# A change to a kernel

A Trainium2 kernel in raw Bass. Each change is traced through the code before it is run; then its result is given, and at the end why.

## The inputs

From the reference program:

~~~python
D_MODEL = 1024
BATCH = 1
SEQ = 512
DEPTH = 1
HEAD_DIM = 64
FOX_HEADS = 6
FOX_WIDTH = FOX_HEADS * HEAD_DIM
POOL_GROUPS = 4
POOL_GROUP_DIM = 64
POOL_WINDOWS = (2, 4, 8, 16)
POOL_WIDTH = POOL_GROUPS * POOL_GROUP_DIM
NSA_HEADS = 6
NSA_KV_HEADS = 2
NSA_REP = NSA_HEADS // NSA_KV_HEADS
NSA_WIDTH = NSA_HEADS * HEAD_DIM
KV_WIDTH = NSA_KV_HEADS * HEAD_DIM
N_BRANCH = 3
CMP_LEN = 32
CMP_STRIDE = 16
CMP_HIDDEN = 256
SEL_BLOCK = 64
SEL_TOPN = 16
WINDOW = 512
FORCE_SCORE = 1.0e4
Q_BLOCK = 128
MIX_WIDTH = FOX_WIDTH + POOL_WIDTH + NSA_WIDTH
IN_SPLITS = (FOX_WIDTH, FOX_WIDTH, FOX_WIDTH, FOX_HEADS, POOL_WIDTH, NSA_WIDTH,
             KV_WIDTH, KV_WIDTH, KV_WIDTH, KV_WIDTH, KV_WIDTH, KV_WIDTH, NSA_HEADS * N_BRANCH)
IN_WIDTH = 3 * FOX_WIDTH + FOX_HEADS + POOL_WIDTH + NSA_WIDTH + 6 * KV_WIDTH + NSA_HEADS * N_BRANCH
MEM_LEN = 256
MEM_HEADS = 4
MEM_HEAD_DIM = D_MODEL // MEM_HEADS
N_GROUPS = 4
EXPERTS_PER_GROUP = 4
FINE_TOP_K = 2
EXPERT_FF = 512
~~~

The reference program's inputs, by name, type and shape:

~~~text
x: float32 [1, 512, 1024]
mem: float32 [1, 256, 1024]
mix_norm_g: float32 [1, 1024]
w_in: float32 [1, 1024, 2584]
fox_forget_b: float32 [1, 6]
pool_w: float32 [1, 4, 64, 64]
pool_scale: float32 [1, 256]
cmp_pe_k: float32 [1, 32, 64]
cmp_pe_v: float32 [1, 32, 64]
cmp_w1_k: float32 [1, 2048, 256]
cmp_w2_k: float32 [1, 256, 64]
cmp_w1_v: float32 [1, 2048, 256]
cmp_w2_v: float32 [1, 256, 64]
nsa_gate_b: float32 [1, 18]
w_out: float32 [1, 1024, 1024]
xattn_norm_g: float32 [1, 1024]
mem_norm_g: float32 [1, 1024]
xattn_wq: float32 [1, 1024, 1024]
xattn_wk: float32 [1, 1024, 1024]
xattn_wv: float32 [1, 1024, 1024]
xattn_wo: float32 [1, 1024, 1024]
ffn_norm_g: float32 [1, 1024]
router_coarse_w: float32 [1, 1024, 4]
router_coarse_b: float32 [1, 4]
router_fine_w: float32 [1, 1024, 16]
router_fine_b: float32 [1, 16]
exp_w_gate: float32 [1, 16, 1024, 512]
exp_w_up: float32 [1, 16, 1024, 512]
exp_w_down: float32 [1, 16, 512, 1024]
final_norm_g: float32 [1024]
~~~

## The kernel

This version passes the check below. Parts that the changes do not touch are left out, as marked.

~~~python
import concourse.bass as bass
from concourse import mybir
from contextlib import ExitStack
F32 = mybir.dt.float32
F32R = mybir.dt.float32r
BF16 = mybir.dt.bfloat16
I32 = mybir.dt.int32
ALU = mybir.AluOpType
ACT = mybir.ActivationFunctionType
AX = mybir.AxisListType
P = 128
D = 1024
KD = D // P
T = 512
NT = T // P
DH = 64
FOX_H = 6
NSA_H = 6
NSA_G = 2
NSA_R = NSA_H // NSA_G
# ... lines 21 to 24 left out
KV_W = NSA_G * DH
SMALL_W = FOX_H + 3 * NSA_H
CMP_LEN, CMP_STRIDE = 32, 16
N_CMP = T // CMP_STRIDE - 1
CMP_PAD = 32
CMP_HID = 256
MEM = 256
MT = MEM // P
MEM_H = 4
# ... lines 34 to 40 left out
PIECE = 2048
RAW = 3
CPART = 1024
SPLIT = 2
MRAW, MSPLIT = 6, 3
# ... lines 46 to 52 stand in the diff
    names = ["fq", "fk", "fv", "ff", "pool", "nq", "kcm", "vcm", "ksl", "vsl", "kwn", "vwn", "gate"]
    widths = [FOX_W, FOX_W, FOX_W, FOX_H, POOL_W, NSA_W] + [KV_W] * 6 + [3 * NSA_H]
    at, out = 0, {}
# ... lines 56 to 59 left out
def build(nc, A, C, out):
    O = offsets()
    with ExitStack() as ctx:
# ... lines 63 to 71 left out
        with nc.sbuf_tensor("ahi", [P, KD, T], F32R) as ahi, nc.sbuf_tensor("alo", [P, KD, T], F32R) as alo:
# ... lines 73 to 78 left out
        with nc.sbuf_tensor("arena_r", [P, 15040], F32R) as arena_r:
            pass
        arena = sb("arena", [P, 15040])
        with nc.sbuf_tensor("cw_hi", [P, CPART], F32R) as cw_hi, nc.sbuf_tensor("cw_lo", [P, CPART], F32R) as cw_lo:
            pass
        gbc = sb("gbc", [P, D])
        tok = sb("tok", [P, 4, D])
        work = sb("work", [P, 2624])
        ident = sb("ident", [P, P])
# ... lines 88 to 95 left out
        wpool = sb("wpool", [P, 2, P])
# ... lines 97 to 107 left out
        KcA = sb("KcA", [P, NSA_G, CMP_PAD], F32R)
        KcB = sb("KcB", [P, NSA_G, CMP_PAD], F32R)
# ... lines 110 to 122 left out
        ps = [ctx.enter_context(nc.psum_tensor(f"ps{i}", [P, 512], F32)) for i in range(8)]
# ... lines 124 to 142 left out
        Vw, at = carve(at, NT, KV_W)
        Fb, _ = carve(vs_at, 16, NSA_G, N_CMP)
        Vc, at = carve(at, NSA_G, NSA_R * DH)
        Pc, at = carve(at, NT, NSA_H, CMP_PAD)
# ... lines 147 to 157 left out
        raw_r, _ = carve(0, 2, PIECE)
        raw_h, _ = carve(NT * D + KD * (T + MEM), 2, PIECE)
# ... lines 160 to 168 left out
        vwT = tok[:, 3, 0:T]
# ... lines 170 to 175 left out
        UW = T + 16
# ... lines 177 to 179 left out
        pooled = work[:, 3 * UW:3 * UW + 2 * T].rearrange("p (f t) -> p f t", f=2)
        identb, maskb, maskc, sut, ones = (bfc[:, P * b:P * (b + 1)] for b in range(5))
        invw, corr, pscale = pcon[:, :, 0:1], pcon[:, :, 1:17], pscale_t[:, :].unsqueeze(2)
        NB = NSA_G * N_CMP
        by_t = "p (h t) -> p h t"
        QA = arena_r[:, fox_end:fox_end + NSA_H * T].rearrange(by_t, t=T)
        KA = {b: arena_r[:, c:c + NSA_G * T].rearrange(by_t, t=T)
# ... lines 187 to 193 stand in the diff
        gsum = work[0:NB, 512:1024].rearrange("p (k n) -> p k n", k=2)
        memhi = mhi[:, :].rearrange("p (k t) -> p k t", k=KD)
        memlo = mlo[:, :].rearrange("p (k t) -> p k t", k=KD)
        xghi = mhi[:, 0:KD * CHUNK].rearrange("p (k t) -> p k t", k=KD)
        xglo = mlo[:, 0:KD * CHUNK].rearrange("p (k t) -> p k t", k=KD)
# ... lines 199 to 206 left out
        def cols(w, c0, n):
            return w[:, c0:c0 + n].rearrange("(k p) n -> p k n", p=P)
        win, wout = A["w_in"][0], A["w_out"][0]
# ... lines 210 to 212 left out
        KEY = {}
        def piece(key, loads, grps):
            KEY[key] = len(pieces)
            for kind, idx, c0, n, eng in grps:
                groups.append((len(pieces), kind, idx, c0, n, eng))
            pieces.append(loads)
        def two(key, w, c0, eng="act"):
            piece(key, [(0, cols(w, c0, 256))], [("F", f, f * P, P, eng) for f in range(2)])
        def pair(key, w, c0, c1, *eng):
            piece(key, [(0, cols(w, c0, P)), (P, cols(w, c1, P))],
                  [("F", f, f * P, P, eng[f] if eng else "act") for f in range(2)])
        piece("fv0", [(0, cols(win, O["fv"], 256))], [("T", t, 0, 256, "act") for t in range(NT)])
        pair("fq1", win, O["fq"] + 256, O["kcm"])
        pair("fk1", win, O["fk"] + 256, O["vcm"])
        two("fq0", win, O["fq"])
        two("fk0", win, O["fk"])
        two("nq0", win, O["nq"], "dve")
        pair("nq1", win, O["nq"] + 256, O["ksl"], "dve", "dve")
# ... lines 231 to 239 stand in the diff
        def quarter(key, w, b, tiles, eng):
            src = w[512 * (b % 2):512 * (b % 2 + 1), 512 * (b // 2):512 * (b // 2 + 1)]
            piece(key, [(0, src.rearrange("(k p) n -> p k n", p=P))],
# ... lines 243 to 253 left out
        ND = len(pieces)
# ... lines 255 to 258 left out
        ORDER = sorted(KEY, key=KEY.get)
        of_piece = [[g for g, x in enumerate(groups) if x[0] == n] for n in range(ND)]
# ... lines 261 to 298 left out
        def evacs(g, eng):
            return sum(x[5] == eng for x in groups[:g + 1])
        UN = []
# ... lines 302 to 305 left out
        LAG_T, LAG_V = 3, 5
# ... lines 307 to 355 left out
        PA = Phase("A", UN, 0)
# ... lines 357 to 361 left out
        grp_done = sem("grp_done")
        evac = {"act": sem("evac_act"), "dve": sem("evac_dve")}
        ident_in = sem("ident_in")
        const_in = sem("const_in")
        const2_in = sem("const2_in")
        small_in = sem("small_in")
        rows_in = sem("rows_in")
# ... lines 369 to 379 left out
        bf_done = sem("bf_done")
# ... lines 381 to 405 left out
        vwT_done = sem("vwT_done")
        vw_tp = sem("vw_tp")
# ... lines 408 to 411 left out
        kc_done = sem("kc_done")
        qk_hi = sem("qk_hi")
        qb_done = sem("qb_done")
        vc_done = sem("vc_done")
        pad_done = sem("pad_done")
        cs_done = sem("cs_done")
        csub_done = sem("csub_done")
        cexp_done = sem("cexp_done")
        pc_done = sem("pc_done")
        pooled_done = sem("pooled_done")
        mix_mm = sem("mix_mm")
        mix_hi = sem("mix_hi")
        mix_lo = sem("mix_lo")
# ... lines 425 to 473 left out
        def _(sp):
# ... lines 475 to 575 left out
            for t in range(NT):
                sp.wait_ge(h_done, N4 + t + 1)
                sp.dma_start(out_t[t], tok[:, t, :]).then_inc(out_done[t], 16)
# ... lines 579 to 581 left out
        def _(pool):
# ... lines 583 to 594 left out
            pool.dma_start(tri, C["tri"]).then_inc(const_in, 16)
            pool.dma_start(bias24[:, 0:FOX_H], A["fox_forget_b"].to_broadcast([P, FOX_H])).then_inc(const_in, 16)
            pool.dma_start(bias24[:, FOX_H:], A["nsa_gate_b"].to_broadcast([P, 3 * NSA_H])).then_inc(const_in, 16)
            for kv, c in enumerate("kv"):
                pool.dma_start(pe2[:, kv, :], A[f"pe_{c}"]).then_inc(const_in, 16)
            pool.dma_start(gf[:, :], A["ffn_norm_g"].rearrange("a (k p) -> p (a k)", p=P),
                           allow_slow_non_contiguous=True).then_inc(const_in, 16)
            pool.dma_start(bf_stage, C["bf"]).then_inc(const2_in, 16)
            pool.dma_start(pcon[:, :, :], C["pool"]).then_inc(const2_in, 16)
            pool.dma_start(pscale_t[:, :], A["pscale"]).then_inc(const2_in, 16)
            for kv, c in enumerate("kv"):
                pool.dma_start(w2[:, kv, :, :], A[f"cmp_w2_{c}"][0].rearrange("(k p) n -> p k n", p=P))\
                    .then_inc(const2_in, 16)
            pool.wait_ge(pad_done, 1)
            for g in range(4):
                lo = DH * (g % 2)
                pool.dma_start(wpool[lo:lo + DH, g // 2, lo:lo + DH], A["pool_w"][0, g]).then_inc(const2_in, 16)
            pool.dma_start(tabs[:, :], C["tabs"]).then_inc(const2_in, 16)
            pool.dma_start(rbias[:, 0:NGRP], A["router_coarse_b"].to_broadcast([P, NGRP])).then_inc(const2_in, 16)
            pool.dma_start(rbias[:, NGRP:], A["router_fine_b"].to_broadcast([P, NEXP])).then_inc(const2_in, 16)
            pool.wait_ge(h_done, NT)
            pool.memset(arena[64:P, 0:fox_end], 0.0).then_inc(rows_zero, 1)
# ... lines 617 to 636 stand in the diff
            for t in range(NT):
                pool.wait_ge(h3_out[t], 16)
            pool.wait_ge(xo_out, 16 * NT)
# ... lines 640 to 650 left out
            def add():
                pool.indirect_dma_start(xod, bass.IndirectOffsetOnAxis(ap=yidx[0:CHUNK, :], axis=0),
                                        tok[0:CHUNK, 2, :], None, compute_op=ALU.add).then_inc(y_out, 16)
# ... lines 654 to 691 left out
        def _(act):
# ... lines 693 to 698 left out
            act.dma_start(ident[:, :], C["ident"]).then_inc(ident_in, 16)
            g_x, g_m, g_f, g_o = (A[n] for n in ("xattn_norm_g", "mem_norm_g", "ffn_norm_g", "final_norm_g"))
            def split(n):
# ... lines 702 to 704 left out
                a.activation(whi[:, n % SPLIT, :], raw[:, n % RAW, :], ACT.Copy).then_inc(hi_done, 1)
            def split_expert(m, h=None):
                full, need = moe_full(m)
                act.wait_ge(full, need if h is None else 16 * h + need)
# ... lines 709 to 712 left out
                else:
                    free = m - MSPLIT + 1
                    act.wait_ge(used, free if h is None else RING * h + free)
                a.activation(moe_split(m)[0], moe_raw(m), ACT.Copy).then_inc(hi_done, 1)
            def square(q, src, dst=None):
                if NT <= q < N3:
                    act.wait_ge(ntp_done, 2 * (q - 1))
                a.activation(tok[:, 2 + q % 2, :] if dst is None else dst, src, ACT.Square, accum_out=stat[:, 0, q:q + 1]).then_inc(ss_done, 1)
            def norm_hi(q, dst, t):
                for b in range(2):
                    act.wait_ge(ntp_done, 2 * q + b + 1)
                    src = ps[4 + 2 * (q % 2) + b][:, :].rearrange("p (k t) -> p k t", k=4)
                    a.activation(dst[:, 4 * b:4 * b + 4, t * P:(t + 1) * P], src, ACT.Copy).then_inc(ntp_hi, 1)
            def part_hi(i):
# ... lines 727 to 730 left out
                a.activation(cw_hi[:, :], cw_raw, ACT.Copy).then_inc(cw_hi_done, 1)
            def heads_out(dst, h0, bank, scale, last_inc=True):
                a.activation(dst[0:64, h0, :], bank[0:64, :], ACT.Copy, scale=scale)
                return a.activation(dst[0:64, h0 + 1, :], bank[64:128, :], ACT.Copy, scale=scale)
# ... lines 735 to 741 stand in the diff
                    else:
                        h = (4 if key == "nq1" else 2 * idx) + e
                        ins = a.activation(QA[rows_, h, :], bank[rows_, :], ACT.Copy, scale=DH ** -0.5)
                return ins
            def compress_in(kv, bank):
# ... lines 747 to 750 left out
            def evacuate(n, only=range(NT)):
                key = ORDER[n]
                for g in of_piece[n]:
                    _, kind, idx, c0, w, eng = groups[g]
                    if idx not in only:
                        continue
                    if eng != "act" and (key, idx) not in HALVED:
                        continue
                    act.wait_ge(grp_done, g + 1)
                    b = ps[bank_of[g]]
                    if (key, idx) in HALVED:
                        halves_in(key, idx, b).then_inc(qk_hi, 1)
                        i = part_after.get((key, idx), NPART) + 1
                        if i < NPART:
                            part_hi(i)
                        continue
                    if key == "fq0":
                        ins = heads_out(Qf, 2 * idx, b, DH ** -0.5)
                    elif key == "fk0":
                        ins = heads_out(Kf, 2 * idx, b, 1.0)
                    elif key in ("fq1", "fk1"):
                        kv = key == "fk1"
                        if idx == 0:
                            ins = heads_out(Kf if kv else Qf, 4, b, 1.0 if kv else DH ** -0.5)
                        else:
                            ins = compress_in(int(kv), b)
                    elif key == "fv0":
                        ins = a.activation(Vf[:, idx, 0:256], b[:, 0:256], ACT.Copy)
                    elif key == "fv1":
                        a.activation(Vf[:, idx, 256:384], b[:, 0:P], ACT.Copy)
                        ins = a.activation(Vs[:, idx, :], b[:, P:2 * P], ACT.Copy)
                    elif key == "win":
                        ins = a.activation(vwT, b[:, :], ACT.Copy)
                    elif key[:2] == "mk":
                        ins = a.activation(KTm[:, 2 * int(key[2]) + idx, :], b[:, 0:MEM], ACT.Copy)
                    elif key[:2] == "mv":
                        c = 512 * (int(key[2]) // 2)
                        ins = a.activation(Vm[:, idx, c:c + 512], b[:, :], ACT.Copy)
                    else:
                        assert key[:2] == "xq"
                        ins = a.activation(QTx[:, 2 * int(key[2]) + idx, :], b[:, :], ACT.Copy,
                                           scale=(D // MEM_H) ** -0.5)
                    ins.then_inc(evac["act"], 1)
                    i = part_after.get((key, idx), NPART) + 1
                    if i < NPART:
                        part_hi(i)
            def split_after(n):
                if n + SPLIT < ND:
                    split(n + SPLIT)
                else:
                    split_expert(n + SPLIT - ND)
            def dense(n):
                evacuate(n)
                if n not in LATE_SPLITS:
                    split_after(n)
# ... lines 806 to 820 left out
            a.activation(wsm2[:, :, 0:SMALL_W], wsm[:, :, :], ACT.Copy).then_inc(sm_hi, 1)
            dense(1)
            act.wait_ge(f_done, 1)
            a.activation(blk[0][:, :, 0:NB], Fb.rearrange("p a b c -> p a (b c)"), ACT.Copy).then_inc(fhi_done, 1)
# ... lines 825 to 827 left out
            a.activation(blk[1][:, :, 0:NB], Fb.rearrange("p a b c -> p a (b c)"), ACT.Copy).then_inc(fhi_done, 1)
            act.wait_ge(scaled_done, 1)
            a.activation(wrt2[:, :, 0:ROUT_W], wrt[:, :, :], ACT.Copy).then_inc(sm_hi, 1)
            dense(3)
            act.wait_ge(z_done, 1)
            a.activation(zz[:, 2, :, :], zz[:, 1, :, :], ACT.Exp).then_inc(zexp_done, 1)
            act.wait_ge(zexp_done, 1)
            a.activation(zz[:, 3, :, 0:FOX_H], zz[:, 2, :, 0:FOX_H], ACT.Ln, bias=1.0).then_inc(zexp_done, 1)
            dense(4)
# ... lines 837 to 851 stand in the diff
                if key == "nq1":
                    act.wait_ge(qk_hi, 3)
                    for e in range(2):
                        src = QA[64 * e:64 * e + 64, :, :].bitcast(F32)
                        a.activation(qb[0][0:64, e:4:2, :], src[:, e:4:2, :], ACT.Copy).then_inc(qb_done, 1)
                        a.activation(qb[1][0:64, e, :], src[:, 4 + e, :], ACT.Copy).then_inc(qb_done, 1)
# ... lines 858 to 860 left out
                if key == "pool":
                    act.wait_ge(kv2_mm, 2)
                    act.wait_ge(pad_done, 1)
# ... lines 864 to 880 stand in the diff
                        s = ph.sidx[k]
                        nk = P * ph.units[k][3]
# ... lines 883 to 889 left out
                    if ph.has(u):
                        i, kind, h, nb = ph.units[u]
                        act.wait_ge(ph.tp_done, u + 1)
                        if kind == "c":
                            if i >= 2:
                                act.wait_ge(ph.pv_done, 9 * (i - 2) + 8)
                            dst, src = PTc[i % 2][h], ps[3 + u % 2][0:NSA_R * CMP_PAD, 0:P]
                        else:
                            s = ph.sidx[u]
                            if s >= len(PTr):
# ... lines 900 to 905 stand in the diff
                        act.wait_ge(ph.pv_done, j + 1)
                        fs, ts = ph.place(q)
                        src = ph.bank(q)[:, 0:P * (fs.stop - fs.start)].rearrange("p (k t) -> p k t", t=P)
                        a.activation(ahi[:, fs, ts], src, ACT.Copy).then_inc(ph.o_hi, 1)
# ... lines 910 to 912 left out
            act.dma_start(gbc[:, :], g_m.to_broadcast([P, D])).then_inc(gain_full, 16)
            dense(KEY["out0"])
            for t in range(MT):
                q = NM + t
                act.wait_ge(mem_in[t], 16)
                act.wait_ge(PA.pv_done, PA.njobs)
# ... lines 919 to 923 left out
            act.dma_start(gbc[:, :], g_x.to_broadcast([P, D])).then_inc(gain_full, 16)
            dense(KEY["out2"])
            dense(KEY["out3"])
            for t in range(NT):
                act.wait_ge(evac["dve"], evacs(of_piece[KEY["out3"]][t], "dve"))
# ... lines 929 to 934 left out
            act.dma_start(gbc[:, :], g_f.to_broadcast([P, D])).then_inc(gain_full, 16)
# ... lines 936 to 945 left out
            act.dma_start(h3d[T:T + P, :], tok[:, 0, :]).then_inc(zero_out, 16)
            act.dma_start(xod[T:T + P, :], tok[:, 0, :]).then_inc(zero_out, 16)
            def square_last(t):
                act.wait_ge(evac["dve"], evacs(of_piece[ND - 1][t], "dve"))
                square(N3 + t, X[:, t, :], H3[:, t, :])
            def router_out(b):
                act.wait_ge(route_mm, b + 1)
                a.activation(rT[:, 2 * P * b:2 * P * (b + 1)], ps[b][0:2 * ROUT_W, 0:2 * P], ACT.Copy).then_inc(rT_done, 1)
# ... lines 954 to 982 left out
            def y_out_half(b, n_used, bank=4):
                act.wait_ge(used, n_used)
                a.activation(tok[0:CHUNK, 2, 512 * b:512 * b + 512], ps[bank + b][0:CHUNK, :], ACT.Copy,
                             scale=yw[0:CHUNK, :]).then_inc(y_done, 1)
# ... lines 987 to 1034 left out
        def _(dve):
# ... lines 1036 to 1070 left out
            def norm_lo(q, dst, hi, t):
                for b in range(2):
# ... lines 1073 to 1075 left out
                    v.tensor_tensor(dst[sl], src, hi[sl].bitcast(F32), ALU.subtract).then_inc(ntp_lo, 1)
            def part_lo(i):
                dve.wait_ge(cw_hi_done, i + 1)
                v.tensor_tensor(cw_lo[:, :], cw_raw, cw_hi[:, :].bitcast(F32), ALU.subtract).then_inc(cw_lo_done, 1)
            def pool_tile(f, bank):
                v.tensor_copy(Ub[:, 16:UW], bank[:, :]).then_inc(evac["dve"], 1)
                dve.wait_ge(evac["dve"], evacs(of_piece[KEY["pool"]][f], "dve"))
# ... lines 1083 to 1094 left out
            def emit_rows(f, half_, s):
# ... lines 1096 to 1101 left out
                if half_:
                    ins.then_inc(pooled_done, 1)
                    dve.wait_ge(pooled_done, f + 1)
            def compress_blocks(kv):
                g_kcm = of_piece[KEY["fq1" if kv == 0 else "fk1"]][1]
                dve.wait_ge(evac["act"], evacs(g_kcm, "act"))
# ... lines 1108 to 1119 left out
            def compress_lo(kv):
                dve.wait_ge(fhi_done, kv + 1)
                v.tensor_tensor(blk[kv][:, :, 64:64 + NB], Fb.rearrange("p a b c -> p a (b c)"),
                                blk[kv][:, :, 0:NB].bitcast(F32), ALU.subtract).then_inc(flo_done, 1)
            def halves_lo(key, idx, bank):
                if (key, idx) == ("nq1", 1):
# ... lines 1126 to 1132 stand in the diff
                        h = (4 if key == "nq1" else 2 * idx) + e
                        ins = v.scalar_tensor_tensor(QA[other, h, :], bank[rows_, :], DH ** -0.5,
                                                     QA[rows_, h, :].bitcast(F32), ALU.mult, ALU.subtract)
                return ins
            def evacuate(n, only=range(NT)):
                key = ORDER[n]
                for g in of_piece[n]:
                    _, kind, idx, c0, w, eng = groups[g]
                    if idx not in only:
                        continue
                    if eng != "dve":
                        continue
                    dve.wait_ge(grp_done, g + 1)
                    b = ps[bank_of[g]]
                    if (key, idx) in HALVED:
                        dve.wait_ge(qk_hi, HALVED[key, idx])
                        halves_lo(key, idx, b).then_inc(evac["dve"], 1)
                    elif key == "pool":
                        pool_tile(idx, b)
                    else:
                        c = 512 * (int(key[-1]) // 2)
                        if key == "out1":
                            dve.wait_ge(x_full[idx], 32)
                        v.tensor_tensor(X[:, idx, c:c + 512], b[:, :], X[:, idx, c:c + 512], ALU.add)\
                            .then_inc(evac["dve"], 1)
            def split_after(n):
                if n + SPLIT < ND:
                    split(n + SPLIT)
                else:
                    split_expert(n + SPLIT - ND)
            def dense(n):
                evacuate(n)
                if n not in LATE_SPLITS:
                    split_after(n)
# ... lines 1167 to 1181 left out
            dve.wait_ge(const_in, 16 * N_CONST)
# ... lines 1183 to 1188 left out
            v.tensor_tensor(wrt, wrt, gf[:, :].unsqueeze(2).to_broadcast([P, KD, ROUT_W]), ALU.mult).then_inc(scaled_done, 1)
            compress_lo(1)
            dve.wait_ge(sm_hi, 2)
            v.tensor_tensor(wrt2[:, :, ROUT_W:], wrt, wrt2[:, :, 0:ROUT_W].bitcast(F32), ALU.subtract).then_inc(sm_lo, 1)
# ... lines 1193 to 1206 left out
            dve.wait_ge(const2_in, 16 * N_CONST2)
            v.tensor_copy(bfc[:, :], bf_stage).then_inc(bf_done, 1)
            for n in range(3, KEY["out0"]):
# ... lines 1210 to 1213 left out
                    link(v.memset(Sa[:, 0:16], 0.0))
                    link(v.memset(Sb[:, 0:16], 0.0))
# ... lines 1216 to 1222 stand in the diff
                    kv = int(ORDER[n] == "nq1")
# ... lines 1224 to 1238 stand in the diff
                            ins = v.tensor_copy(Vc[CMP_PAD * r:CMP_PAD * r + N_CMP, g, DH * r:DH * (r + 1)],
                                                ps[5][0:N_CMP, DH * g:DH * (g + 1)])
                    ins.then_inc(vc_done, 1)
                if ORDER[n] == "fv1":
                    HB = NSA_R * NT
                    for b in range(2):
                        dve.wait_ge(cs_done, b + 1)
# ... lines 1246 to 1250 left out
                        v.tensor_tensor(p3, s3, m.unsqueeze(3).to_broadcast([P, NT, NSA_R, CMP_PAD]), ALU.subtract)\
                            .then_inc(csub_done, 1)
                    dve.wait_ge(cexp_done, 2)
# ... lines 1254 to 1258 left out
                    gates = zz[:, 5, :, FOX_H:].rearrange("p t (h b) -> p t h b", b=3)
                    link(v.tensor_tensor(cst[:, 4, :].rearrange("p (t h) -> p t h", t=NT),
# ... lines 1261 to 1270 stand in the diff
                        s = ph.sidx[k]
                        nk = P * ph.units[k][3]
# ... lines 1273 to 1277 left out
                    if ph.score(u):
                        i, kind, h, nb = ph.units[u]
# ... lines 1280 to 1284 left out
                        if kind in "sw":
                            gate = zz[:, 5, i, FOX_H + 3 * h + 1 + (kind == "w"):FOX_H + 3 * h + 2 + (kind == "w")]
                            ins = v.tensor_scalar(p, p, rden[:, c:c + 1], gate, ALU.mult, ALU.mult)
                        else:
                            ins = v.tensor_scalar(p, p, rden[:, c:c + 1], None, ALU.mult)
                        ins.then_inc(ph.scaled, 1)
                    j = ph.job(k)
                    if j is not None and ph.out_of(j)[2]:
                        q = ph.out_of(j)[0]
                        dve.wait_ge(ph.o_hi, q + 1)
                        fs, ts = ph.place(q)
                        src = ph.bank(q)[:, 0:P * (fs.stop - fs.start)].rearrange("p (k t) -> p k t", t=P)
                        v.tensor_tensor(alo[:, fs, ts], src, ahi[:, fs, ts].bitcast(F32), ALU.subtract)\
# ... lines 1298 to 1320 left out
            v.memset(tok[:, 0, :], 0.0).then_inc(zero_done, 1)
# ... lines 1322 to 1538 left out
        def _(pe):
            mm = nc.tensor.matmul
# ... lines 1541 to 1544 left out
            def part(i):
                kv, q = i // 4, i % 4
# ... lines 1547 to 1549 left out
                pe.wait_ge(flo_done, kv + 1)
                pe.wait_ge(cw_lo_done, i + 1)
                for j in range(4):
                    x = blk[kv][:, 4 * q + j, :]
                    first, end = q == 0 and j == 0, q == 3 and j == 3
# ... lines 1555 to 1560 left out
            def dense(n, only=range(NT)):
# ... lines 1562 to 1566 left out
                for g in of_piece[n]:
                    _, kind, idx, c0, w, eng = groups[g]
                    if idx not in only:
                        continue
                    if before_bank[g] is not None:
                        e = groups[before_bank[g]][5]
                        pe.wait_ge(evac[e], evacs(before_bank[g], e))
# ... lines 1574 to 1577 left out
                    if kind == "H":
# ... lines 1579 to 1584 left out
                        ins.then_inc(grp_done, 1)
# ... lines 1586 to 1588 left out
                    for k in range(KD):
# ... lines 1590 to 1593 left out
                        else:
                            tc = slice(idx * P, (idx + 1) * P)
                            if n == 0 and k == 0:
                                pe.wait_ge(ntp_lo, 2 * (idx + 1))
                            if n == 0 and k == 3 and idx + 1 < NT:
# ... lines 1599 to 1605 stand in the diff
                        pe.wait_ge(gelu_done, 2)
                        for m in range(4):
                            w = 2 * N_CMP
# ... lines 1609 to 1614 stand in the diff
                    pe.wait_ge(h_done, q + 1)
                else:
                    pe.wait_ge(evac["dve"], evacs(of_piece[ND - 1][q - N3], "dve"))
# ... lines 1618 to 1651 left out
            pe.wait_ge(const_in, 16 * N_CONST)
# ... lines 1653 to 1656 left out
            for n in range(5, KEY["out0"]):
                dense(n)
                if ORDER[n] == "pool":
                    pe.wait_ge(gT_done, 1)
                    pe.wait_ge(const2_in, 16 * N_CONST2)
# ... lines 1662 to 1664 left out
                    ins.then_inc(kv2_mm, 1)
                    for g in range(NSA_G):
                        for hb in range(2):
                            ins = mm(ps[5][0:N_CMP, DH * g:DH * (g + 1)], gT[:, 1, hb, N_CMP * g:N_CMP * (g + 1)],
# ... lines 1669 to 1700 stand in the diff
                    bank = ps[3 + u % 2]
                    if u >= 2:
                        pe.wait_ge(ph.pt_done, u - 1)
                    if kind == "c":
                        ins = nc.tensor.transpose(bank[0:NSA_R * CMP_PAD, 0:P],
                                                  Pc[:, i, NSA_R * h:NSA_R * (h + 1), :].rearrange("p r c -> p (r c)"),
                                                  ident[:, :])
                    else:
                        s = ph.sidx[u]
                        pe.wait_ge(ph.scaled, s + 1)
                        for b in range(nb):
# ... lines 1712 to 1717 stand in the diff
                        transpose(ph, k - LAG_T)
                    if ph.score(k):
                        i, kind, h, nb = ph.units[k]
                        s = ph.sidx[k]
                        bank = ps[s % 3]
                        if kind == "x" and k == LAG_T:
# ... lines 1724 to 1729 stand in the diff
                                ins = mm(bank[:, 0:MEM], QTx[:, 2 * h + e, qc], KTm[:, 2 * h + e, :],
                                         start=(e == 0), stop=(e == 1))
                        else:
                            if kind == "f":
                                mm(bank[:, 0:P * nb], Qf[:, h, qc], Kf[:, h, 0:P * nb], start=True, stop=False)
                            else:
                                g = h // NSA_R
                                mm(bank[:, 0:P * nb], QA[:, h, qc], KA[kind][:, g, 0:P * nb], start=True, stop=False)
# ... lines 1738 to 1743 stand in the diff
                    if j is not None:
                        q, first, last = ph.out_of(j)
                        u = k - LAG_V
# ... lines 1747 to 1754 stand in the diff
                        if kind == "x":
                            pt = PTr[ph.sidx[u] % len(PTr)]
                            for f in range(2):
                                for b in range(nb):
                                    c0 = 2 * P * h + P * f
                                    ins = mm(bank[:, P * f:P * (f + 1)], Vm[:, b, c0:c0 + P], pt[:, P * b:P * (b + 1)],
                                             start=(b == 0), stop=(b == nb - 1))
                        else:
# ... lines 1763 to 1769 left out
                            for b in range(nb):
                                for e, hh in enumerate(heads):
                                    if kind == "f":
                                        val = Vf[:, b, DH * hh:DH * (hh + 1)]
                                    else:
                                        g = hh // NSA_R
                                        val = (Vs if kind == "s" else Vw)[:, b, DH * g:DH * (g + 1)]
# ... lines 1777 to 1785 stand in the diff
            dense(KEY["out1"])
            for t in range(MT):
# ... lines 1788 to 1799 left out
            pe.wait_ge(evac["act"], evacs(of_piece[KEY["xq2"]][-1], "act"))
# ... lines 1801 to 1808 left out
            pe.wait_ge(evac["dve"], evacs(len(groups) - 1, "dve"))
# ... lines 1810 to 1925 left out
def constants():
# ... lines 1927 to 1930 left out
    c_end = np.arange(CMP_PAD) * CMP_STRIDE + CMP_LEN - 1
    tok_ = np.arange(NT)[None, :] * P + i[:, None]
    maskc = np.where(tok_[:, :, None] >= c_end[None, None, :], f(0), neg)
    bf = np.concatenate([np.eye(P), np.where(i[None, :] <= i[:, None], 0, neg), maskc.reshape(P, -1),
                         i[:, None] < i[None, :], np.ones((P, P))], axis=1).astype(f)
    pool = np.zeros((P, 2, 17), f)
    for g, w in enumerate(POOL_WINDOWS):
        r = slice(64 * (g % 2), 64 * (g % 2) + 64)
        pool[r, g // 2, 0] = 1.0 / w
# ... lines 1940 to 1948 stand in the diff
    return {"ident": np.eye(P, dtype=f), "tri": (np.arange(T)[None, :] >= i[:, None]).astype(f), "bf": bf,
            "pool": pool, "tabs": tabs, "qrows": qrows, "krows": krows, "crows": crows,
            "ones": np.ones((1, FOX_H, T), f)}
def kernel(**inputs):
# ... lines 1953 to 1960 left out
        return nc.dram_tensor(name, a.shape, mybir.dt.from_np(a.dtype), kind="ExternalInput").ap()
    A = {n: give(f"in_{n}", _np.asarray(inputs[n])) for n in _INS}
# ... lines 1963 to 1966 left out
    C = {n: give(f"c_{n}", a) for n, a in constants().items()}
# ... lines 1968 to 1971 left out
~~~

## The check

Each version is built for the chip and then run in the instruction-level simulator with its race detector on. The run must end, and the outputs must be finite and agree with the reference within bounds. A version can fail by a data race, a semaphore race, a deadlock, NaN or inf, wrong values, a read of memory that it has not written, or a refusal by the build. The simulator fills memory that was never written with NaN and refuses most reads of bytes that still belong to an earlier tile. The race detector takes semaphore waits and drains, with what follows from them, as order. Queue order serves between TensorE's matmuls and transposes, except in the row-tile case below; on another engine it does not order a compute instruction's write after an earlier compute instruction's read, whatever the distance. It also counts as data races, when nothing orders them, two engines on one PSUM bank and 32-partition quadrant, reads included; two matmuls from different row tiles of one tiling mode into one bank and quadrant; and two Pool instructions in which different Q7 cores both read or both write the same 16 partitions, the cores being counted from each operand's start partition. A wait on an engine's compute instruction covers its earlier compute instructions. Most reads of SBUF or PSUM bytes last written under another tensor's name are refused, padding included.

## Change 1, to the kernel above

~~~diff
--- before.py
+++ after.py
@@ -46,7 +46,9 @@
 RING = 2 * MRAW
 DRING = 4
 CHUNK = 96
-N_CONST, N_CONST2, N_ROWS = 6, 12, 11
+N_CONST, N_CONST2, N_ROWS = 6, 12, 7
+PARTS = 3
+LAST_ROW = 64 + 2 * PARTS
 MAXCH = NEXP + (2 * T) // CHUNK + 1
 NLIST = MAXCH + 1
 def offsets():
@@ -187,7 +189,6 @@
               for b, c in (("s", fox_end + NSA_H * T), ("w", fox_end + (NSA_H + NSA_G) * T))}
         KB = {"s": mlo[:, NSA_G * T:2 * NSA_G * T].rearrange(by_t, t=T), "w": cw_hi[:, :].rearrange(by_t, t=T)}
         qb = [m[:, 0:n * T].rearrange(by_t, t=T) for m, n in ((mhi, 4), (mlo, 2))]
-        q_stage = tok[64:66, 0:3, :].rearrange("p a b -> p (a b)").rearrange(by_t, t=T)
         def QB(h):
             return qb[h // 4][:, h % 4, :]
         blk = [m[:, :].rearrange("p (j m) -> p j m", j=16) for m in (mhi, mlo)]
@@ -231,9 +232,8 @@
         two("pool", win, O["pool"], "dve")
         piece("fv1", [(0, cols(win, O["fv"] + 256, P)), (P, cols(win, O["vsl"], P))],
               [("T", t, 0, 256, "act") for t in range(NT)])
-        piece("win", [(0, cols(win, O["vwn"], P)), (P, cols(win, O["kwn"], P))],
-              [("F", 0, 0, P, "act"), ("F", 1, P, P, "dve")])
-        HALVED = {("nq0", 0): 1, ("nq0", 1): 2, ("nq1", 0): 3, ("nq1", 1): 4, ("win", 1): 5}
+        pair("win", win, O["kwn"], O["vwn"], "dve", "act")
+        HALVED = {("nq0", 0): 1, ("nq0", 1): 2, ("nq1", 0): 3, ("nq1", 1): 4, ("win", 0): 5}
         NPART = 8
         cmp_w = [A[f"cmp_w1_{c}"][0].rearrange("(i j p) n -> i p j n", j=4, p=P) for c in "kv"]
         part_after = {(key, f): 2 * m + f for m, key in enumerate(("fq0", "fk0", "nq0", "nq1")) for f in range(2)}
@@ -617,20 +617,17 @@
             pool.wait_ge(rows_zero, 1)
             pool.dma_start(Qf[65:66, :, :], C["ones"]).then_inc(rows_in, 16)
             pool.dma_start(Kf[64:65, :, :], C["ones"]).then_inc(rows_in, 16)
-            for r in (64, 96):
-                pool.dma_start(KcB[r:r + 2, :, :], C["crows"]).then_inc(rows_in, 16)
+            pool.dma_start(KcB[64:LAST_ROW, :, :], C["crows"]).then_inc(rows_in, 16)
             pool.wait_ge(f_done, 2)
             pool.wait_ge(cw_used, NPART)
-            pool.dma_start(q_stage, C["qrows"]).then_inc(rows_in, 16)
             for m in (mhi, mlo, cw_hi):
                 pool.memset(m[64:P, :].bitcast(F32), 0.0).then_inc(rows_zero, 1)
             pool.wait_ge(rows_zero, 4)
             for b in range(2):
                 h0, n = 4 * b, (4, 2)[b]
-                pool.dma_start(qb[b][64:66, 0:n, :], C["qrows"][:, h0:h0 + n, :]).then_inc(rows_in, 16)
+                pool.dma_start(qb[b][64:LAST_ROW, 0:n, :], C["qrows"][:, h0:h0 + n, :]).then_inc(rows_in, 16)
             for b in "sw":
-                for r in (64, 96):
-                    pool.dma_start(KB[b][r:r + 2, :, :], C["krows"]).then_inc(rows_in, 16)
+                pool.dma_start(KB[b][64:LAST_ROW, :, :], C["krows"]).then_inc(rows_in, 16)
             for q in range(NT, N4):
                 rms(q)
             pool.wait_ge(zero_out, 32)
@@ -735,7 +732,7 @@
             def halves_in(key, idx, bank):
                 for e in range(2):
                     rows_ = slice(64 * e, 64 * e + 64)
-                    if (key, idx) in (("nq1", 1), ("win", 1)):
+                    if (key, idx) in (("nq1", 1), ("win", 0)):
                         K_ = KA["s" if key == "nq1" else "w"]
                         a.activation(K_[0:64, e, :], bank[rows_, :], ACT.Copy)
                         ins = a.activation(K_[64:128, e, :], bank[rows_, :], ACT.Copy)
@@ -837,15 +834,35 @@
             act.wait_ge(cum_mm, 1)
             a.activation(cumr[:, 0, :], ps[5][0:FOX_H, :], ACT.Copy).then_inc(cum_done, 1)
             a.activation(cumr[:, 1, :], ps[5][0:FOX_H, :], ACT.Copy, scale=-1.0).then_inc(cum_done, 1)
+            def compress_exp(b):
+                act.wait_ge(csub_done, b + 1)
+                v = Pc[:, :, NSA_R * b:NSA_R * (b + 1), :]
+                a.activation(v, v, ACT.Exp).then_inc(cexp_done, 1)
+            def mixed_hi():
+                act.wait_ge(const2_in, 16 * N_CONST2)
+                for f in range(2):
+                    act.wait_ge(mix_mm, f + 1)
+                    a.activation(ahi[:, 3 + f, :], ps[4 + f][:, :], ACT.Copy, scale=pscale[:, f, :]).then_inc(mix_hi, 1)
             for n in range(4, KEY["out0"]):
-                if n > 4:
+                key = ORDER[n]
+                if key == "fv1":
+                    evacuate(n, (0, 1, 2))
+                    compress_exp(0)
+                    evacuate(n, (3,))
+                    compress_exp(1)
+                    split_after(n)
+                    mixed_hi()
+                elif n > 4 and key != "nq1":
                     dense(n)
-                key = ORDER[n]
+                elif n > 4:
+                    evacuate(n)
                 if key in ("fk0", "nq1"):
                     kv = int(key == "nq1")
                     act.wait_ge(cw_used, 4 * kv + 4)
                     act.wait_ge(bf_done, 1)
                     a.activation(gsum[:, kv, :], ps[6 + kv][64:64 + NB, 0:CMP_HID], ACT.Copy).then_inc(gpart_done, 1)
+                    if kv:
+                        split_after(n)
                     act.wait_ge(gsum_done, kv + 1)
                     a.activation(gtok[:, kv, :], gsum[:, kv, :], ACT.Gelu_apprx_tanh)\
                         .then_inc(gelu_done, 1)
@@ -864,17 +881,6 @@
                     src = ps[4][0:64, 0:2 * N_CMP].rearrange("p (g c) -> p g c", g=NSA_G)
                     for r in (0, 64):
                         a.activation(KcA[r:r + 64, :, 0:N_CMP], src, ACT.Copy).then_inc(kc_hi, 1)
-                if key == "fv1":
-                    for b in range(2):
-                        act.wait_ge(csub_done, b + 1)
-                        v = Pc[:, :, NSA_R * b:NSA_R * (b + 1), :]
-                        a.activation(v, v, ACT.Exp).then_inc(cexp_done, 1)
-            act.wait_ge(const2_in, 16 * N_CONST2)
-            for f in range(2):
-                act.wait_ge(mix_mm, f + 1)
-                a.activation(ahi[:, 3 + f, :], ps[6 + f][:, :], ACT.Copy, scale=pscale[:, f, :]).then_inc(mix_hi, 1)
-            act.wait_ge(vw_tp, 1)
-            a.activation(Vw[:, :, :], ps[5][:, :].rearrange("p (t n) -> p t n", t=NT), ACT.Copy).then_inc(vwT_done, 1)
             def attention(ph, k0=0, k1=None):
                 for k in range(k0, ph.steps if k1 is None else k1):
                     if ph.score(k):
@@ -900,6 +906,9 @@
                                 act.wait_ge(ph.pv_done, (s - len(PTr)) // ph.by + 1)
                             dst, src = PTr[s % len(PTr)][:, 0:P * nb], ps[3 + u % 2][:, 0:P * nb]
                         a.activation(dst, src, ACT.Copy).then_inc(ph.pt_done, 1)
+                    if ph is PA and k == LAG_T + 1:
+                        act.wait_ge(vw_tp, 1)
+                        a.activation(Vw[:, :, :], ps[7][:, :].rearrange("p (t n) -> p t n", t=NT), ACT.Copy).then_inc(vwT_done, 1)
                     j = ph.job(k)
                     if j is not None and ph.out_of(j)[2]:
                         q = ph.out_of(j)[0]
@@ -1126,7 +1135,7 @@
                     dve.wait_ge(cw_used, NPART)
                 for e in range(2):
                     rows_, other = slice(64 * e, 64 * e + 64), slice(64 - 64 * e, 128 - 64 * e)
-                    if (key, idx) in (("nq1", 1), ("win", 1)):
+                    if (key, idx) in (("nq1", 1), ("win", 0)):
                         b = "s" if key == "nq1" else "w"
                         ins = v.tensor_tensor(KB[b][0:64, e, :], bank[rows_, :], KA[b][rows_, e, :].bitcast(F32), ALU.subtract)
                     else:
@@ -1216,7 +1225,10 @@
                 first = part_after.get((ORDER[n], 0), NPART)
                 for i in range(first + 1, min(first + 3, NPART)):
                     part_lo(i)
-                dense(n)
+                if ORDER[n] in ("nq1", "pool"):
+                    evacuate(n)
+                elif ORDER[n] not in ("fv1", "win"):
+                    dense(n)
                 if n == 3:
                     gate_logits()
                 if ORDER[n] in ("fk0", "nq1"):
@@ -1224,15 +1236,13 @@
                     dve.wait_ge(gpart_done, kv + 1)
                     v.tensor_tensor(gsum[:, kv, :], ps[6 + kv][0:NB, 0:CMP_HID], gsum[:, kv, :], ALU.add)\
                         .then_inc(gsum_done, 1)
+                    if kv:
+                        split_after(n)
                 if ORDER[n] == "pool":
-                    dve.wait_ge(rows_in, 16 * N_ROWS)
-                    for b in range(2):
-                        h0, n_ = 4 * b, (4, 2)[b]
-                        v.tensor_tensor(qb[b][96:98, 0:n_, :], q_stage[:, h0:h0 + n_, :], qb[b][64:66, 0:n_, :].bitcast(F32),
-                                        ALU.subtract).then_inc(qb_done, 1)
                     dve.wait_ge(kc_hi, 2)
                     v.tensor_tensor(KcB[0:64, :, 0:N_CMP], ps[4][0:64, 0:2 * N_CMP].rearrange("p (g c) -> p g c", g=NSA_G),
                                     KcA[0:64, :, 0:N_CMP].bitcast(F32), ALU.subtract).then_inc(kc_done, 1)
+                    split_after(n)
                     dve.wait_ge(kv2_mm, 2)
                     for g in range(NSA_G):
                         for r in range(NSA_R):
@@ -1261,10 +1271,12 @@
                                          cst[:, 3, :].rearrange("p (t h) -> p t h", t=NT), gates[:, :, :, 0], ALU.mult))
                     v.tensor_tensor(pall, pall, cst[:, 4, :].unsqueeze(2).to_broadcast([P, 2 * HB, CMP_PAD]), ALU.mult)\
                         .then_inc(pc_done, 1)
-            for f in range(2):
-                dve.wait_ge(mix_hi, f + 1)
-                v.scalar_tensor_tensor(alo[:, 3 + f, :], ps[6 + f][:, :], pscale[:, f, :],
-                                       ahi[:, 3 + f, :].bitcast(F32), ALU.mult, ALU.subtract).then_inc(mix_lo, 1)
+                    split_after(n)
+                    for f in range(2):
+                        dve.wait_ge(mix_hi, f + 1)
+                        v.scalar_tensor_tensor(alo[:, 3 + f, :], ps[4 + f][:, :], pscale[:, f, :],
+                                               ahi[:, 3 + f, :].bitcast(F32), ALU.mult, ALU.subtract).then_inc(mix_lo, 1)
+            evacuate(KEY["win"])
             def attention(ph, k0=0, k1=None):
                 for k in range(k0, ph.steps if k1 is None else k1):
                     if ph.score(k):
@@ -1599,7 +1611,12 @@
                                 norm_transposes(NX + idx + 1, tok[:, idx + 1, :])
                             ins = three(bank[:, 0:w], xh[:, k, tc], xl[:, k, tc], hi[:, k, c0:c0 + w],
                                         lo[:, k, c0:c0 + w], k == 0, k == KD - 1)
-                    ins.then_inc(grp_done, 1)
+                            if k == KD - 1:
+                                ins.then_inc(grp_done, 1)
+                            if ORDER[n] == "fv1" and idx >= 2:
+                                compress_scores(idx - 2, k)
+                    if kind == "F":
+                        ins.then_inc(grp_done, 1)
                     if (ORDER[n], idx) in part_after:
                         part(part_after[ORDER[n], idx])
                     if (ORDER[n], idx) == ("pool", 0):
@@ -1609,6 +1626,24 @@
                             ins = nc.tensor.transpose(ps[6][:, w * m:w * (m + 1)],
                                                       gtok[:, m // 2, P * (m % 2):P * (m % 2 + 1)], ident[0:w, 0:w])
                         ins.then_inc(gT_mm, 1)
+            def compress_scores(b, k):
+                w = NSA_R * CMP_PAD
+                if k == 0:
+                    pe.wait_ge(kc_done, 1)
+                    pe.wait_ge(bf_done, 1)
+                    pe.wait_ge(rows_in, 16 * N_ROWS)
+                    pe.wait_ge(qb_done, 4)
+                    mm(ps[6 + b][:, 0:NT * w].rearrange("p (i r c) -> p i r c", i=NT, r=NSA_R), identb,
+                       maskc.rearrange("p (i c) -> p i c", i=NT).unsqueeze(2).to_broadcast([P, NT, NSA_R, CMP_PAD]),
+                       start=True, stop=False)
+                end = 2 * NSA_R * NT
+                for m in range(3 * k, 3 * k + 3):
+                    r, i = divmod(m // 2, NT)
+                    h, qc, c0 = NSA_R * b + r, slice(i * P, (i + 1) * P), w * i + CMP_PAD * r
+                    q_, k_ = (QB(h), KcB) if m % 2 else (QA[:, h, :], KcA)
+                    ins = mm(ps[6 + b][:, c0:c0 + CMP_PAD], q_[:, qc], k_[:, b, :], start=False, stop=(m == end - 1))
+                if k == KD - 1:
+                    ins.then_inc(cs_done, 1)
             def norm_transposes(q, src=None):
                 src = tok[:, 2 + q % 2, :] if src is None else src
                 if q < N3:
@@ -1669,32 +1704,10 @@
                                      w2[:, 1, hb, :], start=(hb == 0), stop=(hb == 1))
                     ins.then_inc(kv2_mm, 1)
                 if ORDER[n] == "fv1":
-                    pe.wait_ge(kc_done, 1)
-                    pe.wait_ge(bf_done, 1)
-                    pe.wait_ge(rows_in, 16 * N_ROWS)
-                    pe.wait_ge(qb_done, 6)
-                    for b in range(2):
-                        w = NSA_R * CMP_PAD
-                        mm(ps[6 + b][:, 0:NT * w].rearrange("p (i r c) -> p i r c", i=NT, r=NSA_R), identb,
-                           maskc.rearrange("p (i c) -> p i c", i=NT).unsqueeze(2).to_broadcast([P, NT, NSA_R, CMP_PAD]),
-                           start=True, stop=False)
-                        for r in range(NSA_R):
-                            for i in range(NT):
-                                c0 = w * i + CMP_PAD * r
-                                h, qc = NSA_R * b + r, slice(i * P, (i + 1) * P)
-                                mm(ps[6 + b][:, c0:c0 + CMP_PAD], QA[:, h, qc], KcA[:, b, :], start=False, stop=False)
-                                ins = mm(ps[6 + b][:, c0:c0 + CMP_PAD], QB(h)[:, qc], KcB[:, b, :], start=False,
-                                         stop=(r == NSA_R - 1 and i == NT - 1))
-                        ins.then_inc(cs_done, 1)
-            pe.wait_ge(vc_done, 1)
-            pe.wait_ge(csub_done, 2)
-            pe.wait_ge(pooled_done, 2)
-            for f in range(2):
-                mm(ps[6 + f][:, :], wpool[:, f, :], pooled[:, f, :], start=True, stop=True).then_inc(mix_mm, 1)
-            pe.wait_ge(evac["act"], evacs(of_piece[KEY["win"]][0], "act"))
-            for t in range(NT):
-                ins = nc.tensor.transpose(ps[5][:, t * P:(t + 1) * P], vwT[:, t * P:(t + 1) * P], ident[:, :])
-            ins.then_inc(vw_tp, 1)
+                    pe.wait_ge(vc_done, 1)
+                    pe.wait_ge(pooled_done, 2)
+                    for f in range(2):
+                        mm(ps[4 + f][:, :], wpool[:, f, :], pooled[:, f, :], start=True, stop=True).then_inc(mix_mm, 1)
             def transpose(ph, u):
                 if ph.has(u):
                     i, kind, h, nb = ph.units[u]
@@ -1712,6 +1725,15 @@
                             ins = nc.tensor.transpose(bank[:, P * b:P * (b + 1)], Pr[s % len(Pr)][:, P * b:P * (b + 1)],
                                                       ident[:, :])
                     ins.then_inc(ph.tp_done, 1)
+            win_kwn, win_vwn = of_piece[KEY["win"]]
+            def first_transposes():
+                pe.wait_ge(evac["act"], evacs(win_vwn, "act"))
+                pe.wait_ge(csub_done, 2)
+                for t in range(NT):
+                    ins = nc.tensor.transpose(ps[7][:, t * P:(t + 1) * P], vwT[:, t * P:(t + 1) * P], ident[:, :])
+                ins.then_inc(vw_tp, 1)
+                pe.wait_ge(mix_lo, 2)
+                pe.wait_ge(pc_done, 1)
             def attention(ph, k0=0, k1=None):
                 for k in range(k0, ph.steps if k1 is None else k1):
                     if ph is PX:
@@ -1724,6 +1746,8 @@
                             pe.wait_ge(evac["act"], evacs(of_piece[KEY["xq3"]][-1], "act"))
                         if s >= 3:
                             pe.wait_ge(ph.exp_done, s - 2)
+                        elif s == 2 and ph is PA:
+                            pe.wait_ge(evac["dve"], evacs(win_kwn, "dve"))
                         qc = slice(i * P, (i + 1) * P)
                         if kind == "x":
                             for e in range(2):
@@ -1738,6 +1762,8 @@
                                 mm(bank[:, 0:P * nb], QB(h)[:, qc], KB[kind][:, g, 0:P * nb], start=False, stop=False)
                             ins = mm(bank[:, P * i:P * nb], identb, maskb, start=False, stop=True)
                         ins.then_inc(ph.scores_done, 1)
+                    if ph is PA and k == LAG_T:
+                        first_transposes()
                     if ph is PA:
                         transpose(ph, k - LAG_T)
                     j = ph.job(k)
@@ -1747,8 +1773,7 @@
                         i, kind, h, nb = ph.units[u]
                         bank = ph.bank(q)
                         pe.wait_ge(ph.pt_done, u + 1)
-                        if ph is PA and j == 0:
-                            pe.wait_ge(mix_lo, 2)
+                        if ph is PA and q == 2:
                             pe.wait_ge(vwT_done, 1)
                         if first and q >= 3:
                             pe.wait_ge(ph.o_lo, q - 2)
@@ -1777,9 +1802,7 @@
                                     ins = mm(bank[DH * e:DH * (e + 1), 0:P], val, pts[e][:, P * b:P * (b + 1)],
                                              start=(kind == "f" and b == 0), stop=(last and b == nb - 1))
                         ins.then_inc(ph.pv_done, 1)
-            pe.wait_ge(evac["act"], evacs(of_piece[KEY["out0"]][0] - 1, "act"))
-            pe.wait_ge(evac["dve"], evacs(of_piece[KEY["out0"]][0] - 1, "dve"))
-            pe.wait_ge(pc_done, 1)
+            pe.wait_ge(evac["act"], evacs(of_piece[KEY["fv1"]][-1], "act"))
             pe.wait_ge(cumrow_in, 32)
             attention(PA)
             dense(KEY["out0"])
@@ -1940,9 +1963,15 @@
         pool[r, g // 2, 1:17] = w / np.minimum(np.arange(16) + 1, w)
     slopes = np.exp2(f(-8.0) * np.arange(1, NSA_H + 1, dtype=f) / f(NSA_H)).astype(f)
     t = np.arange(T, dtype=f)
-    qrows = np.stack([-slopes[:, None] * t[None, :], np.repeat(slopes[:, None], T, 1)]).astype(f)
-    krows = np.stack([np.ones((NSA_G, T)), np.repeat(t[None], NSA_G, 0)]).astype(f)
-    crows = np.stack([np.ones((NSA_G, CMP_PAD)), np.repeat(c_end[None], NSA_G, 0)]).astype(f)
+    rest = np.stack([-slopes[:, None] * t[None, :], np.repeat(slopes[:, None], T, 1)]).astype(f)
+    parts = []
+    for _ in range(PARTS):
+        top = (rest.view(np.uint32) & np.uint32(0xFFFF0000)).view(f)
+        parts.append(top)
+        rest = rest - top
+    qrows = np.concatenate(parts)
+    krows = np.concatenate([np.stack([np.ones((NSA_G, T)), np.repeat(t[None], NSA_G, 0)])] * PARTS).astype(f)
+    crows = np.concatenate([np.stack([np.ones((NSA_G, CMP_PAD)), np.repeat(c_end[None], NSA_G, 0)])] * PARTS).astype(f)
     row = np.concatenate([np.arange(MAXCH), [4, 3, 2, 1], np.arange(NEXP)]).astype(f)
     tabs = np.concatenate([np.repeat(row[None], P, 0), tok_, np.repeat(CHUNK * np.arange(NLIST + 1)[None], P, 0),
                            T + i[:, None], np.repeat(i[None, :CHUNK], P, 0)], axis=1).astype(f)
~~~

### Trace

1. The diff, in order.
- N_ROWS goes 11 to 7; PARTS = 3 and LAST_ROW = 70 are new.
- `q_stage` goes.
- `win` becomes kwn (idx 0, dve) and vwn (idx 1, act); HALVED follows.
- Pool DMAs write rows 64:70 of KcB, qb and KB.
- `halves_in` and `halves_lo` test ("win", 0).
- Act: `compress_exp` and `mixed_hi` move into the fv1 step; mix banks go from ps[6+f] to ps[4+f]; the nq1 split is later; the Vw copy moves into attention, from ps[7].
- DVE: splits move, the two row subtractions go, mix_lo moves into the fv1 step, win is evacuated after the loop.
- PE: grp_done increments move, `compress_scores` is interleaved in fv1, mix matmuls move into the fv1 step, `first_transposes` is new, the waits before attention are thinner.
- Constants: three truncated parts.

2. Is N_ROWS right? Two "ones" DMAs, one KcB, two qb, two KB make 7, so `16 * N_ROWS` is 112. The old count was 2+2+1+2+4 = 11. It closes. qb_done had 4 Act increments (two e, two copies each) plus 2 DVE; the DVE ones are gone and PE now waits for 4. It closes too.

3. Shapes: `qrows` concatenates three [2, 6, 512] stacks into [6, 6, 512], and rows 64:70 are six. `krows` is [6, 2, 512] and `crows` [6, 2, 32], matching KB and KcB. qb, mlo and cw_hi rows 64:128 are zeroed and `rows_zero` 4 is awaited before their DMAs. The zeroing of KcB is on a left-out line, before `pad_done`.

4. Do the win groups meet their consumers? `pair` takes c0 = kwn for idx 0, "dve", and c1 = vwn for idx 1, "act". Act writes hi for ("win", 0) with qk_hi reaching 5; DVE waits for HALVED 5, then writes KB["w"]. Act copies idx 1 to vwT. Consistent.

5. Can the interleaved fv1 hang? For idx 2, after k = 0, PE waits `kc_done`. DVE gives it in its pool step after kc_hi 2, which Act gives in its own pool step before fv1. None needs fv1 groups. At k = 7 scores m = 21..23 are the last and cs_done rises to 1; idx 3 brings 2. Act evacuates 0, 1, 2, then waits csub_done 1, which DVE gives after cs_done 1. DVE's cexp_done 2 comes after both. No cycle.

6. Banks at the moved mix: ps[4] was read by Act for KcA and by DVE for KcB, ps[5] by DVE for Vc. `pe.wait_ge(vc_done, 1)` follows all of these: DVE waits kc_hi 2 first and issues vc_done after kc_done. So the matmuls into ps[4] and ps[5] are ordered after those reads. In attention, ps[3] is guarded by vwn's evac, ps[4] and ps[5] by mix_lo 2, ps[7] by csub_done 2. The banks close on the printed lines.

7. The Vw copy waits `vw_tp` and gives vwT_done; PE waits it at q == 2. Which units fill q = 0 and 1 is on left-out lines, so whether a "w" job comes earlier cannot be decided. The `LATE_SPLITS` contents are also left out, so whether DVE's bare `evacuate(KEY["win"])` skips a split cannot be decided either.

8. The moved mix also writes SBUF. Act: `a.activation(ahi[:, 3 + f, :], ps[4 + f]..., scale=pscale...)`; DVE: `alo[:, 3 + f, :]`. Question: who still reads ahi and alo then? In-projection T groups read `xh[:, k, tc]` and `xl[:, k, tc]` for k = 0..7. The line choosing xh is left out, but the printed tiles narrow it. An F32R pair of [P, 8, 512], 4096 columns per partition, is needed. `ahi` and `alo` have exactly that shape. mhi and mlo hold blk (16 × 128 = 2048 columns) and then qb. The arena at this stage holds Qf, Kf, QA and KA (6144 + 3072 + 2048 = 11264 columns) plus the V tiles and Pc, out of 15040, so 4096 more do not fit. tok is F32. So ahi and alo hold the normalised x throughout the in-projection, and win, an F group, contracts over k = 3 and 4 as over the rest.

9. Order before: PE issued the mix matmuls after `for n in range(5, KEY["out0"])`, so after dense(win). Act's `mix_mm` wait therefore covered every win read of ahi, since, as the Trainium skill's TensorE page states, matmuls start and complete in program order.

10. Order after: pieces are listed pool, fv1, win. PE runs dense(fv1), then in the same iteration waits vc_done 1 and pooled_done 2 and issues
`mm(ps[4 + f][:, :], wpool..., pooled...).then_inc(mix_mm, 1)`.
Only the next iteration runs dense(win). Act in its fv1 step calls `mixed_hi()`: it waits const2_in, then mix_mm 1, then writes ahi[:, 3, :], then mix_mm 2 and ahi[:, 4, :]. Its dense(win), with the waits on win's grp_done, comes after that.

11. Is there another wait that holds Act back? `mixed_hi` has only const2_in and mix_mm. Before it come evacuate of fv1, two csub_done waits and `split_after(fv1)`, which prepares piece fv1+2 = out0; the most that needs of PE is fv1's own slot being free, since SPLIT = 2. None awaits win. DVE: pc_done, split_after(fv1), mix_hi, then alo[:, 3 + f, :], and only afterwards `evacuate(KEY["win"])`. It has no win wait either.

12. So PE's 2 win groups read ahi[:, 3, :] and ahi[:, 4, :], all 512 columns, while Act overwrites them; alo likewise against DVE. The mix_mm wait covers only PE instructions up to the mix matmul. Nothing orders these reads against the writes, in either direction. If Act lands first, kwn and vwn are also computed from pooled data, finite but wrong.

13. Weighing: the counts, shapes, banks and interleaving close. The one open place that printed lines decide is the unordered overwrite of x in ahi and alo during win, present on every schedule. A race report would precede any value comparison. The residual doubt is the left-out line naming xh. Forecast: a data race.

Verdict before the run: it fails with a data race (chance of passing: 10 in 100).

### Result

The version failed with a data race.

~~~text
RaceCondition: Single-core race (core 0)
WRITE(ahi) without proper synchronization with prior op READ(ahi) which is PE instruction #722, but this WRITE is only synchronized with PE instructions through #709.
Prior Instruction I-4173 :  PE Matmult out=[dt.float32@ps2_set:[[512, 128], [1, 512]]] in=[dt.float32r@ahi_set+1536:[[4096, 128], [1, 512]], dt.float32r@wlo_set+2816:[[4096, 128], [1, 128]]] start_tensor_calc=False stop_tensor_calc=False tile_size=(128, 128) tile_position=(0, 0) 
Current Instruction I-991 : ACT Activation wait:S[mix_mm]>=1 out=[dt.float32r@ahi_set+1536:[[4096, 128], [1, 512]]] in=[dt.float32@ps4_set:[[512, 128], [1, 512]], 0, dt.float32@pscale_t_set:[[2, 128], [1, 1]], 0] func=ActivationFunctionType.Copy  update:S[mix_hi]++1
~~~

## Trying a fix

Steps 8 to 12 found this fault. PE instruction #722 is a win matmul into ps2 that reads ahi+1536, which is slab k = 3. The Act write into ahi+1536 waits only for mix_mm >= 1, which covers PE through #709. Both writers must follow win; alo needs the same order.

~~~diff
--- before.py
+++ after.py
@@ -852,7 +852,8 @@
                     compress_exp(1)
                     split_after(n)
-                    mixed_hi()
                 elif n > 4 and key != "nq1":
                     dense(n)
+                    if key == "win":
+                        mixed_hi()
                 elif n > 4:
                     evacuate(n)
@@ -1273,9 +1274,9 @@
                         .then_inc(pc_done, 1)
                     split_after(n)
-                    for f in range(2):
-                        dve.wait_ge(mix_hi, f + 1)
-                        v.scalar_tensor_tensor(alo[:, 3 + f, :], ps[4 + f][:, :], pscale[:, f, :],
-                                               ahi[:, 3 + f, :].bitcast(F32), ALU.mult, ALU.subtract).then_inc(mix_lo, 1)
             evacuate(KEY["win"])
+            for f in range(2):
+                dve.wait_ge(mix_hi, f + 1)
+                v.scalar_tensor_tensor(alo[:, 3 + f, :], ps[4 + f][:, :], pscale[:, f, :],
+                                       ahi[:, 3 + f, :].bitcast(F32), ALU.mult, ALU.subtract).then_inc(mix_lo, 1)
             def attention(ph, k0=0, k1=None):
                 for k in range(k0, ph.steps if k1 is None else k1):
~~~

Act evacuates win before mixed_hi, so its grp_done wait for the last win group covers every win read of ahi and alo. DVE inherits that order through mix_hi. It must evacuate kwn before waiting for mix_hi, and the patch keeps that order, so no cycle arises. The message puts kwn in ps2, away from ps[4] and ps[5], which stay held longer. The unprinted LATE_SPLITS and attention lines may still hide a second fault. Chance of passing: 77 in 100.

The patched version passed the check.

The run confirms that writing both halves of the mix after win clears the race, with no second fault behind it; the patched version was not run on a chip. The patch cures the fault. It gives up the overlap of the mix evacuation with win, while the early mix matmuls in ps[4] and ps[5] stay. The two moves were not tested apart. That no cycle arises rested partly on left-out lines, and the run bears it out. That DVE must evacuate kwn before it waits for `mix_hi` is not shown: on the printed lines neither Act's evacuation of vwn nor `mixed_hi` waits for DVE's evacuation of kwn. The order kept is safe, and the other order was not run.

## Why change 1 failed

The rule, stated by the check and reported by the message: a write must be ordered after earlier reads by another engine through semaphore waits or drains, with what follows from them; a wait on an engine's compute instruction covers that one, its earlier compute instructions and what that engine had itself waited for by then, not its later ones.

In the kernel before the change the mix matmuls followed the loop `for n in range(5, KEY["out0"])`, win included, so the wait for `mix_mm` covered win's reads as well.

A chip is exposed too: the Trainium skill's architecture page calls unsynchronised access by independent engines a real hazard. The values of the failing version were not compared.

The trace in hindsight. Steps 10 to 12 decided it. A detail of step 1 is false: the exponentials of `compress_exp` already stood in Act's fv1 step, after `dense(n)`. Within that step the first now moves ahead of the last evacuation, and the second follows that evacuation, ahead of `split_after(n)`.

Step 8 inferred that xh is `ahi`, since the naming line is left out; the message settles it. Step 11's reading of `split_after` rested partly on left-out lines; the missing order in the message agrees with it. The `alo` race of step 12 is not named by the message and stays likely; the patched version orders that write through mix_hi. Step 6's guard of ps[3] by vwn's evac depends on unprinted bank numbers; the patched version kept it and passed. Both doubts of step 7 are settled by that pass: the wait for `vwT_done` at q == 2 and DVE's bare `evacuate(KEY["win"])` are unchanged in the patched version.

To carry over. When a producer matmul is hoisted ahead of other matmuls, check each buffer that its evacuation overwrites: the semaphore on the hoisted matmul covers only PE instructions up to it, not the later readers of that buffer.
